# A change to a kernel

A Trainium2 kernel in raw Bass. Each change is traced through the code before it is run; then its result is given, and at the end why.

## The inputs

From the reference program:

~~~python
D_MODEL = 1024
BATCH = 1
SEQ = 256
DEPTH = 2
DEC_BATCH = 8
DEC_SEQ = 8
PAST_LEN = 2048
PAGE_SIZE = 128
D_A = D_MODEL // 2
H_A = 4
HD_A = D_A // H_A
CHUNK = 128
D_B = D_MODEL // 2
H_B = 8
BH_B = D_B // H_B
CONV_W = 4
LRU_C = 8.0
D_C = D_MODEL // 2
HG_C = 16
G_C = D_C // HG_C
P_STATE = 64
N_BRANCH = 3
D_BR = D_MODEL // 2
IN_COLS = 2 * D_A + 2 * D_B + D_C + N_BRANCH * D_MODEL
D_FF = 11 * D_MODEL // 4
N_EXPERTS = 8
TOP_K = 2
D_EXP = D_FF // 2
N_DENSE = (DEPTH + 1) // 2
N_MOE = DEPTH // 2
EPS = 1e-6
kernel_name = 'hybrid_gmlp_rglru_s5_decoder_step'
F32 = jnp.float32
~~~

The reference program's inputs, by name, type and shape:

~~~text
x_prompt: float32 [1, 256, 1024]
x_sample: float32 [8, 8, 1024]
state_conv_b: float32 [2, 8, 3, 512]
state_lru_b: float32 [2, 8, 512]
state_s5_re: float32 [2, 8, 32, 64]
state_s5_im: float32 [2, 8, 32, 64]
norm_mix_g: float32 [2, 1024]
w_in: float32 [2, 1024, 5632]
b_gate: float32 [2, 3072]
a_ln_g: float32 [2, 512]
a_ln_b: float32 [2, 512]
a_ws: float32 [2, 4, 128, 128]
a_bs: float32 [2, 4, 128]
b_conv_w: float32 [2, 4, 512]
b_conv_b: float32 [2, 512]
b_wa: float32 [2, 8, 64, 64]
b_ba: float32 [2, 512]
b_wx: float32 [2, 8, 64, 64]
b_bx: float32 [2, 512]
b_lam: float32 [2, 512]
c_lam_re: float32 [2, 32, 64]
c_lam_im: float32 [2, 32, 64]
c_log_dt: float32 [2, 32]
c_b_re: float32 [2, 32, 64, 16]
c_b_im: float32 [2, 32, 64, 16]
c_c_re: float32 [2, 32, 16, 64]
c_c_im: float32 [2, 32, 16, 64]
c_d: float32 [2, 512]
c_glu_w: float32 [2, 512, 512]
c_glu_b: float32 [2, 512]
w_branch: float32 [2, 3, 512, 1024]
w_out: float32 [2, 1024, 1024]
norm_ffn_g: float32 [2, 1024]
ffn_w_gate: float32 [1, 1024, 2816]
ffn_w_up: float32 [1, 1024, 2816]
ffn_w_down: float32 [1, 2816, 1024]
moe_router_w: float32 [1, 1024, 8]
moe_router_b: float32 [1, 8]
moe_w_gate: float32 [1, 8, 1024, 1408]
moe_w_up: float32 [1, 8, 1024, 1408]
moe_w_down: float32 [1, 8, 1408, 1024]
final_norm_g: float32 [1024]
~~~

## The kernel

This version passes the check below. Parts that the changes do not touch are left out, as marked.

~~~python
from contextlib import ExitStack
import concourse.bass as bass
from concourse import mybir
ALU = mybir.AluOpType
ACT = mybir.ActivationFunctionType
F32 = mybir.dt.float32
F32R = mybir.dt.float32r
AX_X = mybir.AxisListType.X
P = 128
D, DEPTH, SEQ, NSEQ, TS = 1024, 2, 256, 8, 8
T = SEQ + NSEQ * TS
KD = D // P
DB = D // 2
KB = DB // P
# ... lines 15 to 18 left out
NST = 16
SLOT_N = 24
HG = 16
LC, NCH = TS, T // TS
NP = SEQ // LC
ST_TRANS, ST_K, ST_U, ST_INJECT, ST_T, ST_Y, ST_Z, ST_GLU = 1, 4, 5, 7, 9, 12, 17, 20
NEXP = 8
FT = 11
EPS = 1e-6
TOKS = (0, 128, 192)
# ... lines 29 to 35 left out
SLOTS = 128
# ... lines 37 to 176 left out
def build(nc, x_in, small_in, final_in, router_in, rb_in, pl_in, rows_in, w_in, w_br, w_glu, w_wo, w_gu, w_dn, w_moe,
          y_out, va_out, conv_out, lru_out, s5_out):
    plan = Plan()
    A, V = plan.a, plan.v
    with ExitStack() as ctx:
        at = [-(-nc.sbuf_base // 32) * 32]
        def sb(name, shape, dt=F32, where=None):
            size = 4
            for w in shape[1:]:
                size *= w
            t = nc.alloc_sbuf_tensor_at(name, shape, dt, offset=at[0] if where is None else where)
            if where is None:
                at[0] += -(-size // 32) * 32
            return t
# ... lines 191 to 193 left out
        hn_at = at[0]
        hn_hi, hn_lo = sb("hn_hi", [P, KD, T], F32R), sb("hn_lo", [P, KD, T], F32R)
        small = sb("small", [P, DEPTH, NSM])
        half = sb("half", [P, DEPTH, N_HALF])
        final = sb("final", [P, KD])
        sq_hn = sb("sq_hn", [P, KD, T], where=hn_at + 4 * KD * T)
# ... lines 200 to 206 left out
        eye = sb("eye", [P, HG])
# ... lines 208 to 211 left out
        rs = sb("rs", [P, T])
        tmp = sb("tmp", [P, T])
        sp_at = at[0]
# ... lines 215 to 221 stand in the diff
        rm = sb("rm", [P, 8, 3])
        revidx = sb("revidx", [P, NEXP])
        powers_at = at[0]
        E = sb("E", [P, 2, DEPTH * NST, NP])
        up = sb("up", [P, 2, DEPTH * NST, LC + 1])
# ... lines 227 to 233 stand in the diff
        whole_at = at[0]
        raw += [sb(f"raw{RAW + i}", [P, CHUNK]) for i in range(WHOLE)]
        w_at = at[0]
        w_hi = [sb(f"w_hi{i}", [P, CHUNK], F32R) for i in range(SPLIT)]
        w_lo = [sb(f"w_lo{i}", [P, CHUNK], F32R) for i in range(SPLIT)]
        th_at = at[0]
# ... lines 240 to 244 left out
        lnr = sb("lnr", [P, 3])
        s5_last_at = at[0]
        s5_last = sb("s5_last", [P, 2, NST, NLAST])
# ... lines 248 to 254 stand in the diff
        mix_at = at[0]
        mix = sb("mix", [P, 7936])
# ... lines 257 to 263 stand in the diff
        acc_at = at[0]
        acc = sb("acc", [P, KD, T])
        bpow = sb("bpow", [P, 2, NST // 2, LC * HG], where=acc_at)
        cpow = sb("cpow", [P, 2, NST, (LC + 1) * HG])
        sx = sb("sx", [P, 2, NST, NCH])
        cross = sb("cross", [P, NST // 2, (LC + 1) * HG], where=at[0] - 5120)
        assert at[0] - acc_at == 33792
        def part(name, tile, k=KB):
            return sb(name, [P, k, T], F32R, where=mix_at + 4 * T * tile)
        ya_hi, ya_lo = part("ya_hi", 4), part("ya_lo", 8)
        yb_hi, yb_lo = sb("yb_hi", [P, KB, T], F32R, where=mix_at + 4 * 6656), part("yb_lo", 12)
        yc_hi, yc_lo = part("yc_hi", 0), part("yc_lo", 16)
        glu_t = sb("glu_t", [P, KB, T], where=mix_at + 4 * 4 * T)
        yc = sb("yc", [P, KB, T], where=mix_at + 4 * 8 * T)
        acc_hi, acc_lo = part("acc_hi", 4, KD), sb("acc_lo", [P, KD, T], F32R, where=acc_at)
        def over(name, shape, dt, where):
            size = 4 * shape[1] * (shape[2] if len(shape) > 2 else 1)
            return sb(name, shape, dt, where), where + -(-size // 32) * 32
# ... lines 282 to 285 left out
        assert cur <= mix_at
        uraw.append(sb(f"uraw{URAW - 1}", [P, UCHUNK], where=whole_at))
        silu = sb("silu", [P, 3, T], where=w_at)
        next_at = w_at + 4 * 3 * T
        next_bcomp = [sb(f"next_bcomp{c}", [P, NST, HG], where=next_at + 1024 * c) for c in range(2)]
        next_pow = [sb(f"next_pow{i}", [P, 2, NST // 2, (LC + 1) * HG], where=next_at + 2048 + 9216 * i) for i in range(2)]
        assert next_at + 2048 + 2 * 9216 <= th_at
        next_bbar = sb("next_bbar", [P, 2, NST, 2 * HG], where=raw_at)
        next_cross = sb("next_cross", [P, NST // 2, (LC + 1) * HG], where=raw_at + 4096)
        next_t = [sb(f"next_t{i}", [P, NST, HG], where=raw_at + 4096 + 1024 * i) for i in range(4)]
        hid_hi, cur = over("hid_hi", [P, FT, T], F32R, mix_at)
# ... lines 297 to 304 left out
        assert cur <= at[0] <= nc.sbuf_usable_end, (cur, at[0], nc.sbuf_usable_end)
        cur, mraw, mw_hi, mw_lo = e_at, [None] * MRAW, [None] * MSPLIT, [None] * MSPLIT
        mraw[0], cur = over("mraw0", [P, MCHUNK], F32, cur)
        sq_fin = sb("sq_fin", [P, KD, T], where=e_at)
        mraw[1], cur = over("mraw1", [P, MCHUNK], F32, cur)
        assert cur <= mix_at
# ... lines 311 to 313 left out
        mraw[3], cur = over("mraw3", [P, MCHUNK], F32, mix_at)
# ... lines 315 to 322 left out
        assert cur <= at[0]
# ... lines 324 to 327 left out
        cur = pl_at
# ... lines 329 to 333 left out
        before, cur = over("before", [P, P], F32, cur)
# ... lines 335 to 344 left out
        x_lo = [sb(f"x_lo{q}", [P, 2, 2, SLOTS], F32R, where)
                for q, where in enumerate((cur, cur + 16 * SLOTS, sp_at, zr_at))]
        assert cur + 32 * SLOTS <= s5_last_at
        bank = [ctx.enter_context(nc.psum_tensor(f"bank{i}", [P, 512], F32)) for i in range(5)]
        s5_bank = ctx.enter_context(nc.psum_tensor("s5_bank", [P, 2, 512], F32))
        bank += [s5_bank[:, 0], s5_bank[:, 1], ctx.enter_context(nc.psum_tensor("bank7", [P, 512], F32))]
# ... lines 351 to 366 stand in the diff
        n_ph = DEPTH * NST * (NP + LC + 1)
        phase, turns_n = (cpow[:, c, :, :].rearrange("p s n -> p (s n)")[:, 512:512 + n_ph].rearrange("p (n j) -> p n j", j=NP + LC + 1)
                          for c in range(2))
        mag = sx[:, 0, :, :].rearrange("p s n -> p (s n)")[:, 0:DEPTH * NST * (LC + 1)].rearrange("p (n j) -> p n j", j=LC + 1)
        def sm(name, l, i=0, n=1, t=None):
            return (small if t is None else t)[:, l, SM[name] + i:SM[name] + i + n]
# ... lines 373 to 392 left out
        k_full, k_ready, k_written, k_cleared = sem("k_full"), sem("k_ready"), sem("k_written"), sem("k_cleared")
        u_ready, u_written, u_loaded = sem("u_ready"), sem("u_written"), sem("u_loaded")
        states_full, states_free, states_ready = sem("states_full"), sem("states_free"), sem("states_ready")
        toep_loaded, z_written, z_loaded = sem("toep_loaded"), sem("z_written"), sem("z_loaded")
        a_full, a_free = sem("a_full"), sem("a_free")
# ... lines 398 to 441 left out
        first = [min(plan.split[k] for k in plan.chunks if k in plan.split and k[1] == l) for l in range(DEPTH)]
        count_of = {"a": a_full, "v": v_full, "lo": lo_ready, "half": half_read}
# ... lines 444 to 453 left out
        def u_reader(l, g, u):
# ... lines 455 to 459 left out
            return (v_full, vb + g // 2 + 1 + UNIT_V * u) if g % 2 else (a_full, ab + g // 2 + 1 + UNIT_A * u)
# ... lines 461 to 472 left out
            return plan.moe_v + c + 1 + N_CHUNK * it
        def up_done(it, b):
# ... lines 475 to 480 stand in the diff
                for e in range(2):
                    item(p, e, 2 * p + e, 2 * p + (base + e), False)
# ... lines 483 to 500 left out
        def _(sync):
            for l in range(DEPTH):
# ... lines 503 to 505 left out
                for key in plan.order:
# ... lines 507 to 514 left out
                    tile = {"uc": 0, "xb": 8, "ua": 12, "gb": 16}
# ... lines 516 to 528 left out
                if l == 0:
                    s0 = plan.split[("unit", l)]
                    with sync.Fori(0, N_UNITS) as u:
                        for g in range(UNIT_G):
                            sync.wait_ge(lo_ready, s0 + g + 1 - URAW + UNIT_G * u)
# ... lines 534 to 546 left out
            for k in range(0, KD, 2):
                sync.wait_ge(hn_ready, 8 * 2 * DEPTH + k + 2)
# ... lines 549 to 551 left out
            sync.wait_ge(stored, 48 * DEPTH)
            sync.wait_ge(va_stored, 16 * DEPTH)
        @block.gpsimd
        def _(pool):
            n = [0]
            def chain(ins):
                n[0] += 1
                ins.then_inc(pool_done, 1)
                pool.wait_ge(pool_done, n[0])
# ... lines 561 to 585 left out
            pool.wait_ge(x_loaded[1], 16)
            load_layer(0)
            load_ln(0)
# ... lines 589 to 599 stand in the diff
            chain(pool.tensor_copy(mag[:, :, 1], sp[:, R_R]))
            w = 1
            while w < LC:
                top = mag[:, :, w:w + 1].to_broadcast([P, DEPTH * NST, w])
# ... lines 604 to 606 left out
            for l in range(DEPTH):
# ... lines 608 to 612 left out
                for k in ("c_re", "c_im"):
                    c = mat(k, 512).rearrange("p (s g h) -> p s g h", g=2, h=HG)
# ... lines 615 to 622 left out
                if l:
                    pool.wait_ge(next_ready, 1)
                    pool.dma_start(bbar_dram, next_bbar[:, :, :, :]).then_inc(bbar_stored, 16)
                    for h in range(2):
                        pool.wait_ge(next_ready, 2 + h)
                        pool.dma_start(bpow_dram[h], next_pow[h][:, :, :, 0:LC * HG]).then_inc(bpow_stored[h], 16)
# ... lines 629 to 638 left out
                    for h in range(2):
                        pool.dma_start(cpow[:, :, NST // 2 * h:NST // 2 * h + NST // 2], cpow_dram[h]).then_inc(cpow_loaded, 16)
# ... lines 641 to 650 left out
                if l:
                    pool.wait_ge(turned_full, 8 * l + 4)
                    pool.dma_start(bpow[:, :, :, :], bpow_dram[1]).then_inc(bpow_loaded, 16)
# ... lines 654 to 669 stand in the diff
                pool.wait_ge(pads_ready, l + 1)
                if l:
                    pool.wait_ge(stored, 48 * l)
# ... lines 673 to 675 left out
                    chain(pool.tensor_copy(conv_last[:, k, 3:].rearrange("p (b s) -> p b s", s=3), seg[:, k, :, TS:SEG]))
                pool.dma_start(conv_out[l], conv_last[:, :, :].rearrange("p k n -> p (k n)")).then_inc(stored, 16)
                pool.sem_inc(ends_read, 1)
# ... lines 679 to 696 stand in the diff
                pool.dma_start(lru_out[l], lru_last[:, :, :].rearrange("p k n -> p (k n)")).then_inc(stored, 16)
                pool.wait_ge(stored, 48 * (l + 1))
            pool.wait_ge(x_ready, 24)
# ... lines 700 to 703 left out
        def _(act):
            n = [0]
            def chain(ins):
                n[0] += 1
                ins.then_inc(act_done, 1)
                act.wait_ge(act_done, n[0])
            def evac(key, rows_, cols):
                b, q, _ = A.of[key]
                act.wait_ge(a_full, q + 1)
                return a_bank[b][0:rows_, 0:cols]
            def split(l, upto):
                while todo and plan.split[todo[0]] <= first[l] + upto and todo[0][1] == l:
# ... lines 716 to 722 left out
                    act.activation(w_hi[g % SPLIT][:, :], raw[slot][:, :], ACT.Copy).then_inc(hi_ready, 1)
            def high(it, c):
# ... lines 725 to 727 left out
                act.activation(mw_hi[c % MSPLIT][:, :], mraw[slot][:, :], ACT.Copy).then_inc(hi_ready, 1)
            def unit_high(u, g):
# ... lines 730 to 734 left out
                act.activation(unit_ring(u, g)[0][:, 0:w], uraw[g % URAW][:, 0:w], ACT.Copy).then_inc(hi_ready, 1)
# ... lines 736 to 739 left out
            def norm(key, r, between=None):
                for k in range(KD if r < 2 * DEPTH else 0):
# ... lines 742 to 755 left out
                act.activation(rs[:, :], evac(key, P, T), ACT.Sqrt, bias=eps[:, :], scale=1.0 / D).then_inc(a_free, 1)
                if between:
                    between()
                if r < 2 * DEPTH:
                    for k in range(KD):
                        act.wait_ge(xn_ready, 8 * r + k + 1)
                        act.activation(hn_hi[:, k], squares[r % 2][:, k], ACT.Copy).then_inc(hnh_ready, 1)
            def phases(m):
# ... lines 764 to 769 left out
                if m == 3:
                    chain(act.activation(phase, phase, ACT.Square))
                    act.activation(up[:, 0], phase[:, :, NP:], ACT.Copy, scale=-2.0, bias=1.0).then_inc(phase_act, 1)
                    act.activation(E[:, 0], phase[:, :, 0:NP], ACT.Copy, scale=-2.0, bias=1.0).then_inc(phase_act, 1)
# ... lines 774 to 778 left out
            act.activation(sp[:, R_DT].rearrange("p (l n) -> p l n", l=DEPTH), small[:, :, SM["log_dt"]:SM["log_dt"] + NST],
# ... lines 780 to 782 left out
            for l in range(DEPTH):
# ... lines 784 to 786 left out
                if l == 0:
# ... lines 788 to 792 left out
                    act.activation(router_hi, router[:, :, :], ACT.Copy).then_inc(router_hi_ready, 1)
                    act.activation(router_w[:, 2 * KD * NEXP:], ident[:, 0:P - NEXP], ACT.Copy).then_inc(router_hi_ready, 1)
                for m in range(KB):
# ... lines 796 to 805 stand in the diff
                    for b in range(3):
                        act.activation(v_tok[:, b, 256 * j:256 * j + 256], evac(("va", l, j, b), P, 256),
                                       ACT.Gelu_apprx_tanh).then_inc(a_free, 1)
                def turn(h):
                    for i in range(4 * h, 4 * h + 4):
                        act.wait_ge(turned_full, 8 * l + i + 1)
                        c, t0 = i % 4 // 2, 8 * h + 4 * (i % 2)
                        act.activation(b_t[:, c, t0:t0 + 4].rearrange("p s n -> p (s n)"), s5_bank[:, i % 2], ACT.Copy)\
                            .then_inc(turned_free, 1)
                def tap(m):
# ... lines 816 to 818 left out
                    w0, b0 = sm("conv_w", l, m), sm("conv_b", l, m)
# ... lines 820 to 825 left out
                for m in range(KB):
# ... lines 827 to 832 left out
                    src = evac(("xb", l, m), P, T)
                    chain(act.activation(xbuf[:, m, 3:3 + SEQ], src[:, 0:SEQ], ACT.Copy))
                    act.activation(xbuf[:, m, 3 + SEQ:].rearrange("p (b s) -> p b s", s=SEG)[:, :, 3:SEG],
                                   src[:, SEQ:T].rearrange("p (b s) -> p b s", s=TS), ACT.Copy).then_inc(a_free, 1)
                tap(KB - 1)
                def gate(k, m):
                    b, vq, _ = V.of[("branch", l, k, m)]
                    src = evac(("gate", l, k, m), P, T)
# ... lines 841 to 845 left out
                    act.activation(th[:, q % 2], src, ACT.Tanh, scale=0.5, bias=sm("b_gate", l, 8 * k + m, t=half))\
                        .then_inc(a_free, 1)
                def z_gelu(ct):
                    act.wait_ge(y_full, KB * l + ct + 1)
                    act.activation(zy[:, ct], y_banks[ct][:, 0:8 * NCH], ACT.Gelu_apprx_tanh).then_inc(z_ready, 1)
                for s in range(SLOT_N):
                    split(l, 14 + s if s < 8 else upto((s - 8) // 8, s % 8))
                    if s < 8:
                        name, dst = (("ua", ug), ("gb", gbg))[s // 4]
                        act.activation(dst[:, s % 4], evac((name, l, s % 4), P, T), ACT.Gelu_apprx_tanh).then_inc(a_free, 1)
                    else:
                        gate((s - 8) // 8, s % 8)
                    if s == 3:
                        for g in range(8):
                            dst, bias = ((lru_a, "ba"), (lru_i, "bx"))[g // 4]
                            act.activation(dst[:, g % 4], evac(("ri", l, g), P, T), ACT.Tanh, scale=0.5,
                                           bias=sm(bias, l, g % 4, t=half)).then_inc(a_free, 1)
# ... lines 863 to 882 left out
                    if s == 7:
                        act.wait_ge(xc_used, l + 1)
                        act.activation(ya_hi[:, :, :], ug, ACT.Copy).then_inc(y_hi_ready, 1)
                    if s == 9:
                        act.wait_ge(yb_ready, l + 1)
                        act.activation(yb_hi[:, :, :], gbg, ACT.Copy).then_inc(y_hi_ready, 1)
                    if s == ST_GLU:
                        for m in range(KB):
                            act.activation(glu_t[:, m], evac(("glu", l, m), P, T), ACT.Tanh, scale=0.5,
                                           bias=sm("glu_b", l, m, t=half)).then_inc(a_free, 1)
                    if s == ST_GLU + 2:
                        for m in range(KB):
                            act.wait_ge(yc_ready, KB * l + m + 1)
                            act.activation(yc_hi[:, m], yc[:, m], ACT.Copy).then_inc(y_hi_ready, 1)
                def acc_high(m):
                    act.wait_ge(acc_ready, KD * l + m + 1)
                    act.activation(acc_hi[:, m], acc[:, m], ACT.Copy).then_inc(acc_hi_ready, 1)
# ... lines 900 to 906 left out
                for k in range(KD):
# ... lines 908 to 912 left out
                    act.activation(hn_hi[:, k], x[:, k], ACT.Identity, scale=sm("g_ffn", l, k)).then_inc(hnh_ready, 1)
# ... lines 914 to 918 left out
                else:
                    act.activation(ident_r[:, :], ident[:, :], ACT.Copy).then_inc(ident_r_ready, 1)
                    act.activation(tmp[:, :], evac(("logits_t",), P, T), ACT.Copy).then_inc(a_free, 1)
                    act.wait_ge(sum_full, 2)
                    act.activation(rs_t[:, :], sum_bank[:, 0:3], ACT.Sqrt, bias=eps[:, :], scale=1.0 / D).then_inc(root_ready, 1)
                    for i in range(12):
# ... lines 925 to 930 left out
                        act.activation((tok_hi, tok_lo)[i % 6 // 3][:, b, 512 * h:512 * h + 512], evac(("tok", i), P, 512),
                                       ACT.Copy).then_inc(a_free, 1)
# ... lines 933 to 936 left out
                    act.activation(comb_hi[:, :, :], comb[:, :, :], ACT.Copy).then_inc(comb_hi_ready, 1)
                    high(0, 1)
                    continue
                ab, vb, s0 = A.of[("unit", l)], V.of[("unit", l)], plan.split[("unit", l)]
                hb = 0
                for u in range(N_UNITS):
                    def usplit(g):
                        unit_high(u + g // UNIT_G, g % UNIT_G)
                    def hid_high(f):
                        act.wait_ge(v_free, vb + f + 1 + UNIT_V * u)
                        act.activation(hid_hi[:, f], silu[:, f % 3], ACT.Copy).then_inc(hid_hi_ready, 1)
# ... lines 948 to 1035 left out
        def _(dve):
            n = [0]
            def chain(ins):
                n[0] += 1
                ins.then_inc(dve_done, 1)
                dve.wait_ge(dve_done, n[0])
# ... lines 1042 to 1086 left out
            dve.tensor_reduce(eye[:, :], ident[:, :].rearrange("p (b h) -> p h b", h=HG), AX_X, ALU.add).then_inc(eye_ready, 1)
# ... lines 1088 to 1167 left out
            for l in range(DEPTH):
# ... lines 1169 to 1176 left out
                def inputs(out, t, to):
# ... lines 1178 to 1187 left out
                    for c in range(2):
                        for g in range(2):
                            rng = slice(64 * g, 64 * g + 64)
                            dve.tensor_copy(to[rng, c, :, HG * g:HG * g + HG], out[c][rng]).then_inc(bbar_ready, 1)
# ... lines 1192 to 1219 left out
                def powered(out, of, n0, j, ahead):
                    for i in range(6):
                        power_step(i, out, of, n0, j, cross)
                        if i in ahead:
                            split(l, ahead[i])
                def input_powers(h, ahead):
# ... lines 1226 to 1228 left out
                    half_ = slice(NST // 2 * h, NST // 2 * h + NST // 2)
                    b_ = [bcomp[c][:, half_] for c in range(2)]
# ... lines 1231 to 1234 left out
                def output_powers(h, ahead):
# ... lines 1236 to 1238 left out
                    half_ = slice(NST // 2 * h, NST // 2 * h + NST // 2)
                    if l == 0 and h == 0:
                        dve.wait_ge(k_cleared, 16 * DEPTH)
                        dve.wait_ge(phase_act, 2)
                    dve.wait_ge(c_ready, 2)
                    powered([cpow[:, c, half_] for c in range(2)], [c[:, half_, i] for i in range(2) for c in cs],
# ... lines 1245 to 1281 left out
                input_powers(1, {0: 14, 3: 15})
                def k_diag():
                    dve.wait_ge(k_full, l + 1)
# ... lines 1285 to 1294 stand in the diff
                    s0, n0 = half_ * i, l * NST + half_ * i
                    v = [s5_bank[:, c, 0:half_ * NCH].rearrange("p (s c) -> p s c", c=NCH) for c in range(2)]
                    er, ei = (E[:, c, n0:n0 + half_] for c in range(2))
                    t = tmp[:, 0:half_ * NP].rearrange("p (s c) -> p s c", c=NP)
                    z0, z1 = zr[:, 0], zr[:, 1]
                    full = [P, half_, NP]
                    if i == 0:
                        dve.wait_ge(ah0_ready, l + 1)
                        dve.wait_ge(k_written, 16 * (l + 1))
                        chain(dve.memset(sx[:, :, :, 0:1], 0.0))
                    chain(dve.tensor_tensor(decay[:, :, :], restart[:, :].unsqueeze(1).to_broadcast(full),
                                            sp[:, R_R8, n0:n0 + half_].unsqueeze(2).to_broadcast(full), ALU.mult))
# ... lines 1307 to 1315 left out
                    for c in range(2):
                        ins = dve.tensor_tensor(s5_last[:, c, s0:s0 + half_, 1:], v[c][:, :, NP:], ah0[:, c, s0:s0 + half_], ALU.add)
# ... lines 1318 to 1327 left out
                    o0, o1 = (sx[:, c, s0:s0 + half_, 1:NP + 1] for c in range(2))
# ... lines 1329 to 1335 left out
                    for c in range(2):
                        chain(dve.tensor_copy(s5_last[:, c, s0:s0 + half_, 0:1], sx[:, c, s0:s0 + half_, NP:NP + 1]))
                    for c, h0 in enumerate((h0r, h0i)):
                        chain(dve.tensor_copy(sx[:, c, s0:s0 + half_, NP:], h0[:, s0:s0 + half_]))
                    dve.sem_inc(states_ready, 1)
                def conv():
                    for k in range(KB):
                        w = lambda i: sm("conv_w", l, 4 * i + k)
# ... lines 1344 to 1370 left out
                def lru():
# ... lines 1372 to 1380 left out
                    chain(dve.tensor_tensor(t, a0, sm("lru_h0", l, 0, 32).rearrange("p (k b) -> p k b", b=NSEQ), ALU.mult))
# ... lines 1382 to 1405 left out
                    dve.tensor_tensor(acc_lo[:, m], acc[:, m], acc_hi[:, m].bitcast(F32), ALU.subtract).then_inc(acc_lo_ready, 1)
                def glu():
# ... lines 1408 to 1414 stand in the diff
                    split(l, 14 + s if s < 8 else upto((s - 8) // 8, s % 8))
                    if s == 4:
# ... lines 1417 to 1457 left out
                def scaled_low(k):
                    dve.wait_ge(hnh_ready, 16 * l + 8 + k + 1)
                    dve.scalar_tensor_tensor(hn_lo[:, k], x[:, k], sm("g_ffn", l, k), hn_hi[:, k].bitcast(F32), ALU.mult,
# ... lines 1461 to 1539 left out
                ab, vb, s0 = A.of[("unit", l)], V.of[("unit", l)], plan.split[("unit", l)]
                hb = 0
                def next_constants(k):
# ... lines 1543 to 1546 left out
                    if 0 <= k < 12:
                        h = k // 6
                        half_ = slice(NST // 2 * h, NST // 2 * h + NST // 2)
# ... lines 1550 to 1553 left out
                    if 12 <= k < 24:
                        h = k // 6 - 2
                        half_ = slice(NST // 2 * h, NST // 2 * h + NST // 2)
# ... lines 1557 to 1566 left out
                for u in range(N_UNITS):
# ... lines 1568 to 1574 left out
                    for g in range(UNIT_G):
# ... lines 1576 to 1579 left out
                        if g < 2 * FT and g % 2 == 0:
                            f = g // 2
                            dve.wait_ge(a_full, ab + f + 1 + UNIT_A * u)
# ... lines 1583 to 1726 left out
        def _(pe):
# ... lines 1728 to 1745 left out
            def product(out, w, rhs, full):
                for k, (a, b) in enumerate(zip(w, rhs)):
                    mm = pe.matmul(out, a, b, start=(k == 0), stop=(k == len(w) - 1))
                mm.then_inc(full, 1)
            def product3(out, w_h, w_l, x_h, x_l, full=None, start=True, stop=True, ready=None, after=None):
                n = len(w_h)
                for k in range(n):
# ... lines 1753 to 1756 left out
                    mm = pe.matmul(out, w_l[k], x_h[k], start=False, stop=stop and k == n - 1)
                    if full is not None and k == n - 1:
                        mm.then_inc(full, 1)
# ... lines 1760 to 1762 left out
            def norm(key, r):
# ... lines 1764 to 1766 left out
                for k in range(1 if r else KD):
                    if not r:
                        pe.wait_ge(sq_ready, k + 1)
                    mm = pe.matmul(out, ones[:, :], squared(r)[:, k], start=k == 0, stop=k == (0 if r else KD - 1))
                mm.then_inc(a_full, 1)
# ... lines 1772 to 1774 left out
            def project(key, ready=None, after=None):
                w_h, w_l = parts(key)
                product3(a_take(key)[:, 0:T], cols(w_h), cols(w_l), hh, hl, a_full, ready=ready, after=after)
# ... lines 1778 to 1789 left out
            for l in range(DEPTH):
                norm(("norm1", l), 2 * l)
                for m in range(KB):
                    project(("uc", l, m), None if m else lambda k: pe.wait_ge(hn_ready, 8 * 2 * l + k + 1))
                for j in range(2):
                    for i in range(2):
                        w_h, w_l = (w[:, :].rearrange("p (k n) -> p k n", k=4) for w in parts(("va", l, j, i)))
                        for b, t0 in enumerate(TOKS):
# ... lines 1798 to 1800 left out
                            product3(out, [hn_hi[:, 4 * i + k, t0:t0 + P] for k in range(4)],
                                     [hn_lo[:, 4 * i + k, t0:t0 + P] for k in range(4)],
                                     [w_h[:, k] for k in range(4)], [w_l[:, k] for k in range(4)],
                                     a_full if i else half_read if b == 2 else None, start=i == 0, stop=i == 1)
                def turn(h):
# ... lines 1806 to 1809 left out
                    for i in range(4 * h, 4 * h + 4):
# ... lines 1811 to 1814 left out
                        for j in range(4):
                            mm = pe.transpose(s5_bank[:, i % 2, P * j:P * j + P], bpow[:, i % 4 // 2, 4 * (i % 2) + j], ident[:, :])
                        mm.then_inc(turned_full, 1)
# ... lines 1818 to 1820 left out
                def k_of():
# ... lines 1822 to 1827 left out
                    for s in range(NST):
                        j, k = 32 * (s % 4), s // 4
                        for c in range(2):
                            mm = pe.matmul(y_bank[j:j + 32, P * k:P * k + P], bbar[:, c, s], cpow[:, c, s, 0:P],
                                           start=c == 0, stop=c == 1)
                    mm.then_inc(k_full, 1)
                def inject(i):
                    if i == 0:
                        pe.wait_ge(turned_free, 8 * (l + 1))
                        pe.wait_ge(u_loaded, 128 * (l + 1))
                    else:
                        pe.wait_ge(states_free, 2 * l + 1)
                    half_ = NST // 2
                    for s in range(half_):
# ... lines 1842 to 1848 stand in the diff
                    if ct == 0 and n == 0:
                        pe.wait_ge(toep_loaded, 128 * (l + 1))
                        pe.wait_ge(k_ready, l + 1)
                        pe.wait_ge(states_ready, 2 * (l + 1))
                        pe.wait_ge(states_free, 2 * (l + 1))
                    if ct == 2 and n == 0:
                        pe.wait_ge(z_ready, KB * l + 1)
                    s0 = NST // 2 * (ct // 2)
                    if n < 8:
# ... lines 1858 to 1870 stand in the diff
                for s in range(SLOT_N):
                    if s < 8:
                        project((("ua", "gb")[s // 4], l, s % 4))
# ... lines 1874 to 1880 left out
                    if s == 3:
                        pe.wait_ge(xc_ready, l + 1)
                        for g in range(8):
                            w = mat(("wa", "wx")[g // 4], 512)[:, P * (g % 4):P * (g % 4) + P]
                            product(a_take(("ri", l, g))[:, 0:T], [w], [xc[:, g % 4]], a_full)
                    if s == 4:
                        pe.wait_ge(v_ready, l + 1)
                        pe.wait_ge(layer_prepared, 2 * (l + 1))
                        for h in range(H_A):
                            out = v_take(("mixed", l, h))
                            c = slice(P * h, P * h + P)
# ... lines 1892 to 1901 left out
                    if s == ST_GLU:
                        pe.wait_ge(z_loaded, 128 * (l + 1))
                        for m in range(KB):
# ... lines 1905 to 1911 stand in the diff
                    w_h, w_l = parts(("wo", l, m))
                    product3(v_take(("wo", l, m))[:, 0:T], cols(w_h), cols(w_l), tiles_of(acc_hi, KD), tiles_of(acc_lo, KD),
                             v_full, ready=None if m else lambda k: pe.wait_ge(acc_lo_ready, KD * l + k + 1))
                if l == 1:
# ... lines 1916 to 1918 left out
                    product3(a_take(("logits_t",))[:, 0:T], w_h, w_l, hh, hl, a_full,
                             ready=lambda k: pe.wait_ge(hn_ready, 8 * (2 * l + 1) + k + 1))
                    pe.wait_ge(sum_ready, 2)
                    for b, t0 in enumerate(TOKS):
                        mm = pe.matmul(sum_bank[:, b:b + 1], squares[1][:, 0, t0:t0 + P], ones[:, 0:1], start=True, stop=True)
                    mm.then_inc(sum_full, 1)
                    def logits():
                        pe.wait_ge(a_free, A.of[("logits_t",)][1] + 1)
                        out = a_take(("logits",))
                        for b, t0 in enumerate(TOKS):
                            mm = pe.matmul(out[:, NEXP * b:NEXP * b + NEXP], tmp[:, t0:t0 + P], ident[:, 0:NEXP],
                                           start=True, stop=True)
                        mm.then_inc(a_full, 1)
# ... lines 1932 to 1945 left out
                    for i in range(12):
# ... lines 1947 to 1952 left out
                        for j in range(4):
                            mm = pe.matmul(out[:, P * j:P * j + P],
                                           (hn_hi, hn_lo)[i % 6 // 3][:, 4 * h + j, TOKS[b]:TOKS[b] + P], ident_r[:, :],
                                           start=True, stop=True)
                        mm.then_inc(a_full, 1)
                    continue
                ab, vb, s0 = A.of[("unit", l)], V.of[("unit", l)], plan.split[("unit", l)]
                hb = 0
                for u in range(N_UNITS):
                    for g in range(UNIT_G):
# ... lines 1963 to 1966 left out
                        pe.wait_ge(lo_ready, s0 + g + 1 + UNIT_G * u)
                        if g < 2 * FT:
                            f = g // 2
                            if g % 2 == 0:
                                pe.wait_ge(a_free, ab + (f - 2 if f >= 3 else 0) + UNIT_A * u)
                                product3(a_bank[f % 3][:, 0:T], cols(w_h), cols(w_l), hh, hl, a_full,
# ... lines 1973 to 1982 left out
            def gather(no, out, q):
                pe.wait_ge(small_free, no - 3)
                for j in range(2):
                    c = slice(P * (2 * q + j), P * (2 * q + j) + P)
                    for i, t in enumerate((tok_hi, tok_lo)):
                        for b in range(3):
                            mm = pe.matmul(out[:, 2 * SLOTS * j:2 * SLOTS * j + 2 * SLOTS], t[:, b, c],
                                           disp[:, b].rearrange("p e n -> p (e n)"),
                                           start=i == 0 and b == 0, stop=i == 1 and b == 2)
                mm.then_inc(small_full, 1)
# ... lines 1993 to 2001 left out
            def round_(r):
# ... lines 2003 to 2011 left out
                def item(p, e, u, it, last):
# ... lines 2013 to 2016 left out
                    def transposed(b):
                        out = small_take(f"T{b}")
                        pe.wait_ge(v_free, up_done(it, b))
                        for j, k in enumerate(BLK_TILES[b]):
                            mm = pe.transpose(out[:, SLOTS * j:SLOTS * j + SLOTS], hid[:, P * k:P * k + P], ident[:, :])
                        mm.then_inc(small_full, 1)
# ... lines 2023 to 2038 left out
                    for b in range(4):
# ... lines 2040 to 2048 left out
                        for i, t in enumerate((comb_hi, comb_lo)):
                            for b in range(3):
                                mm = pe.matmul(out[:, 0:NEXP + 2], disp[:, b, e], t[:, b], start=i == 0 and b == 0,
                                               stop=i == 1 and b == 2)
                        mm.then_inc(small_full, 1)
                        out = small_take("S")
                        for b, p0 in enumerate((0, 0, 64)):
                            mm = pe.matmul(out[:, TOKS[b] + p0:TOKS[b] + P], disp[:, b, e], ident_r[:, p0:P],
                                           start=True, stop=True)
                        mm.then_inc(small_full, 1)
# ... lines 2059 to 2176 left out
    got = run_bass_kernel_spmd(nc, [feed], core_ids=[0]).results[0]
# ... lines 2178 to 2185 left out
~~~

## The check

Each version is built for the chip and then run in the instruction-level simulator with its race detector on. The run must end, and the outputs must be finite and agree with the reference within bounds. A version can fail by a data race, a semaphore race, a deadlock, NaN or inf, wrong values, a read of memory that it has not written, or a refusal by the build. The simulator fills memory that was never written with NaN and refuses most reads of bytes that still belong to an earlier tile.

## Change 1, to the kernel above

~~~diff
--- before.py
+++ after.py
@@ -215,7 +215,7 @@
         sp = sb("sp", [P, 22, DEPTH * NST])
         zr_at = at[0]
         zr = sb("zr", [P, 2, NST // 2, NP])
-        kp = sb("kp", [P, KB, LC, HG], where=at[0] - 2048)
+        kp = sb("kp", [P, LC, KB, HG], where=at[0] - 2048)
         decay = sb("decay", [P, NST // 2, NP])
         lg = sb("lg", [P, 3, NEXP])
         rt = sb("rt", [P, 6, 3, NEXP])
@@ -227,7 +227,7 @@
         powers_end = at[0]
         pl_at = at[0]
         pl = sb("pl", [P, NPL])
-        drive = sb("drive", [P, 2 * NST, NCH], where=pl_at)
+        drive = sb("drive", [P, 8, KB, NCH], where=pl_at)
         bs_row = sb("bs_row", [P, DB])
         raw_at = at[0]
         raw = [sb(f"raw{i}", [P, CHUNK]) for i in range(RAW)]
@@ -248,7 +248,7 @@
         lru_last = sb("lru_last", [P, KB, NLAST])
         conv_last = sb("conv_last", [P, KB, NLAST * (CONVW - 1)])
         e_at = at[0]
-        toep = sb("toep", [P, 2 * NST, P])
+        toep = sb("toep", [P, 8, LC, KB, HG])
         b_t = sb("b_t", [P, 2, NST, P], where=e_at)
         xbuf = sb("xbuf", [P, KB, XB])
         at[0] = e_at + 22528
@@ -257,7 +257,7 @@
         bbar = sb("bbar", [P, 2, NST, 2 * HG], where=whole_at)
         bcomp = [sb(f"bcomp{c}", [P, NST, HG], where=whole_at + 4096 + 1024 * c) for c in range(2)]
         ln_rows = sb("ln_rows", [P, 2, DB], where=mix_at + 4 * 3840)
-        uc = sb("uc", [P, KB, LC, NCH], where=mix_at)
+        uc = sb("uc", [P, LC, KB, NCH], where=mix_at)
         zy = sb("zy", [P, KB, 8 * NCH], where=mix_at)
         squares = [sb("squares0", [P, KD, T], where=mix_at), sb("squares1", [P, KD, T], where=mix_at + 4 * 12 * T)]
         y_fin = sb("y_fin", [P, KD, T], where=mix_at + 4 * 2560)
@@ -351,16 +351,16 @@
         bbar_dram = nc.dram_tensor("bbar_scratch", [P, 2, NST, 2 * HG], F32).ap()
         bpow_dram = nc.dram_tensor("bpow_scratch", [2, P, 2, NST // 2, LC * HG], F32).ap()
         cpow_dram = nc.dram_tensor("cpow_scratch", [2, P, 2, NST // 2, (LC + 1) * HG], F32).ap()
-        u_dram = nc.dram_tensor("u_scratch", [DEPTH, 8, HG, KB, LC, NCH], F32).ap()
-        k_dram = nc.dram_tensor("k_scratch", [DEPTH, 8, HG, KB, (2 * LC - 1) * HG], F32).ap()
-        z_dram = nc.dram_tensor("z_scratch", [DEPTH, 2, LC, HG, KB, 4, NCH], F32).ap()
+        u_dram = nc.dram_tensor("u_scratch", [DEPTH, 8, HG, LC, KB, NCH], F32).ap()
+        k_dram = nc.dram_tensor("k_scratch", [DEPTH, 8, HG, 2 * LC - 1, KB * HG], F32).ap()
+        z_dram = nc.dram_tensor("z_scratch", [DEPTH, 2, LC, HG, 4, KB, NCH], F32).ap()
         a_bank, v_bank, y_bank = bank[0:3], bank[3:5], bank[7]
         y_banks = (bank[7], bank[5], bank[6], bank[7])
         def tiles(t, off, n=KB):
             return t[:, off:off + n * T].rearrange("p (k t) -> p k t", k=n)
         xc, ug, gbg = (tiles(mix[:, :], i * KB * T) for i in range(1, 4))
         v_tok = mix[:, 5120:6656].rearrange("p (b c) -> p b c", b=3)
-        zc = tiles(mix[:, :], 5120)
+        zc = mix[:, 5120:6400].rearrange("p (t k c) -> p t k c", t=LC, k=KB)
         lru_i = tiles(mix[:, :], 6656)
         accf = acc[:, :, :].rearrange("p k t -> p (k t)")
         lru_a, lru_d = tiles(accf, 0), tiles(accf, KB * T)
@@ -475,6 +475,11 @@
             return plan.moe_v + b + 1 + 8 * it
         def down_done(it, q):
             return plan.moe_v + 4 + q + 1 + 8 * it
+        def group(t, q):
+            return t[:, q % 8, q // 8]
+        def y_cols(i):
+            at_ = NCH * (2 * (i % 4) + i // 4)
+            return slice(at_, at_ + NCH)
         def items(engine, r, item):
             base = 0 if isinstance(r, int) else NEXP * r
             with engine.Fori(0, N_PAIRS - 1) as p:
@@ -589,11 +594,10 @@
             pool.dma_start(final[:, :], final_in).then_inc(small_loaded, 16)
             pool.dma_start(router[:, :, :], router_in).then_inc(small_loaded, 16)
             pool.dma_start(rb[:, :], rb_in.to_broadcast([P, NEXP])).then_inc(small_loaded, 16)
-            gap = (LC - 1) * HG
-            none = cpow[:, 0, :, :].rearrange("p s n -> p (s n)")[:, 0:KB * gap].rearrange("p (k n) -> p k n", k=KB)
+            none = cpow[:, 0, :, :].rearrange("p s n -> p (s n)")[:, 0:(LC - 1) * KB * HG]
             chain(pool.memset(none, 0.0))
             for l in range(DEPTH):
-                pool.dma_start(k_dram[l, :, :, :, 0:gap].rearrange("g h k n -> (g h) k n"), none).then_inc(k_cleared, 16)
+                pool.dma_start(k_dram[l, :, :, 0:LC - 1].rearrange("g h j n -> (g h) (j n)"), none).then_inc(k_cleared, 16)
             pool.memset(bbar[:, :, :, :], 0.0).then_inc(bbar_clear, 1)
             pool.wait_ge(decays_done, 1)
             chain(pool.memset(mag[:, :, 0], 1.0))
@@ -654,16 +658,16 @@
                 pool.wait_ge(k_ready, l + 1)
                 if l == 0:
                     pool.wait_ge(k_cleared, 16 * DEPTH)
-                pool.dma_start(k_dram[l, :, :, :, (LC - 1) * HG:].rearrange("g h k n -> (g h) k n"),
-                              kp[:, :, :, :].rearrange("p k j h -> p k (j h)")).then_inc(k_written, 16)
+                pool.dma_start(k_dram[l, :, :, LC - 1:].rearrange("g h j n -> (g h) (j n)"),
+                              kp[:, :, :, :].rearrange("p j k h -> p (j k h)")).then_inc(k_written, 16)
                 pool.wait_ge(u_written, 16 * (l + 1))
                 if l == 0:
                     pool.wait_ge(cpow_ready, 2)
                     pool.wait_ge(bbar_ready, 4)
                 for t in range(LC):
                     p0 = HG * (LC - 1 - t)
-                    pool.dma_start(drive[p0:p0 + HG].rearrange("p (k g) c -> p k g c", k=KB),
-                                  u_dram[l, :, :, :, t].rearrange("g h k c -> h k g c")).then_inc(u_loaded, 16)
+                    pool.dma_start(drive[p0:p0 + HG].rearrange("p g k c -> p g (k c)"),
+                                  u_dram[l, :, :, t].rearrange("g h k c -> h g (k c)")).then_inc(u_loaded, 16)
                 pool.wait_ge(v_ready, l + 1)
                 pool.dma_start(va_out[l], v_tok[64:128, 2, :]).then_inc(va_stored, 16)
                 pool.wait_ge(a_free, A.of[("xb", l, KB - 1)][1] + 1)
@@ -679,18 +683,18 @@
                 pool.wait_ge(k_written, 16 * (l + 1))
                 pool.wait_ge(states_full, 2 * (l + 1))
                 for t in range(LC):
-                    p0, n0 = HG * (LC - 1 - t), HG * (LC - 1 - t)
-                    pool.dma_start(toep[p0:p0 + HG].rearrange("p (k g) n -> p k g n", k=KB),
-                                  k_dram[l, :, :, :, n0:n0 + P].rearrange("g h k n -> h k g n")).then_inc(toep_loaded, 16)
+                    p0, j0 = HG * (LC - 1 - t), LC - 1 - t
+                    pool.dma_start(toep[p0:p0 + HG].rearrange("p g j k h -> p g (j k h)"),
+                                  k_dram[l, :, :, j0:j0 + LC].rearrange("g h j n -> h g (j n)")).then_inc(toep_loaded, 16)
                 pool.wait_ge(z_ready, KB * (l + 1))
                 for i in range(4):
-                    pool.dma_start(z_dram[l, i % 2, :, :, 2 * (i // 2):2 * (i // 2) + 2].rearrange("t h k j c -> (t h) (k j c)"),
-                                  zy[:, i]).then_inc(z_written, 16)
+                    pool.dma_start(z_dram[l, i % 2, :, :, :, 2 * (i // 2):2 * (i // 2) + 2].rearrange("t h j k c -> (t h) j (k c)"),
+                                  zy[:, i].rearrange("p (j n) -> p j n", j=4)).then_inc(z_written, 16)
                 pool.wait_ge(z_written, 64 * (l + 1))
                 pool.wait_ge(va_stored, 16 * (l + 1))
                 for g in range(8):
-                    pool.dma_start(zc[HG * g:HG * g + HG].rearrange("p k (t c) -> p k t c", t=LC),
-                                  z_dram[l, g % 2, :, :, :, g // 2].rearrange("t h k c -> h k t c")).then_inc(z_loaded, 16)
+                    pool.dma_start(zc[HG * g:HG * g + HG].rearrange("p t k c -> p t (k c)"),
+                                  z_dram[l, g % 2, :, :, g // 2].rearrange("t h k c -> h t (k c)")).then_inc(z_loaded, 16)
                 pool.wait_ge(states_ready, 2 * (l + 1))
                 pool.dma_start(s5_out[l], s5_last[:, :, :, :].rearrange("p c s n -> p (c s n)")).then_inc(stored, 16)
                 pool.wait_ge(lru_ready, l + 1)
@@ -796,10 +800,10 @@
                     split(l, m + 2)
                     if l == 0 and m:
                         phases(m)
-                    act.activation(uc[:, m], evac(("uc", l, m), P, T).rearrange("p (c s) -> p s c", s=LC), ACT.Copy)\
+                    act.activation(uc[:, :, m], evac(("uc", l, m), P, T).rearrange("p (c s) -> p s c", s=LC), ACT.Copy)\
                         .then_inc(a_free, 1)
                 act.wait_ge(a_free, A.of[("uc", l, KB - 1)][1] + 1)
-                act.dma_start(u_dram[l].rearrange("g h k s c -> (g h) (k s c)"), uc[:, :, :, :].rearrange("p k s c -> p (k s c)"))\
+                act.dma_start(u_dram[l].rearrange("g h s k c -> (g h) (s k c)"), uc[:, :, :, :].rearrange("p s k c -> p (s k c)"))\
                     .then_inc(u_written, 16)
                 for j in range(2):
                     split(l, 7 + 2 * j)
@@ -1285,10 +1289,10 @@
                     dve.wait_ge(eye_ready, 1)
                     src = y_bank[:, :].rearrange("p (k j h) -> p k j h", k=KB, j=LC)
                     for k in range(KB):
-                        dve.scalar_tensor_tensor(kp[:, k, 0], eye[:, :], sm("c_d", l, k), src[:, k, 0], ALU.mult, ALU.add)\
+                        dve.scalar_tensor_tensor(kp[:, 0, k], eye[:, :], sm("c_d", l, k), src[:, k, 0], ALU.mult, ALU.add)\
                             .then_inc(dve_done, 1)
                         n[0] += 1
-                    chain(dve.tensor_copy(kp[:, :, 1:], src[:, :, 1:]))
+                    chain(dve.tensor_copy(kp[:, 1:].rearrange("p j k h -> p k j h"), src[:, :, 1:]))
                     dve.sem_inc(k_ready, 1)
                 def states(i, ahead):
                     half_ = NST // 2
@@ -1408,7 +1412,7 @@
                     dve.wait_ge(z_loaded, 128 * (l + 1))
                     dve.wait_ge(a_free, A.of[("glu", l, 3)][1] + 1)
                     for m in range(KB):
-                        turned = [t.rearrange("p (t c) -> p t c", t=LC) for t in (glu_t[:, m], zc[:, m])]
+                        turned = [glu_t[:, m].rearrange("p (t c) -> p t c", t=LC), zc[:, :, m]]
                         dve.scalar_tensor_tensor(yc[:, m].rearrange("p (c t) -> p t c", t=LC), turned[0], 1.0, turned[1],
                                                  ALU.add, ALU.mult).then_inc(yc_ready, 1)
                 for s in range(SLOT_N):
@@ -1842,7 +1846,7 @@
                         for c in range(2):
                             for g in range(2):
                                 mm = pe.matmul(s5_bank[64 * g:64 * g + 64, c, NCH * s:NCH * s + NCH],
-                                               b_t[:, c, half_ * i + s, 64 * g:64 * g + 64], drive[:, 2 * (half_ * i + s) + g],
+                                               b_t[:, c, half_ * i + s, 64 * g:64 * g + 64], group(drive, 2 * (half_ * i + s) + g),
                                                start=True, stop=True)
                     mm.then_inc(states_full, 1)
                 def y_part(ct, n):
@@ -1858,13 +1862,13 @@
                         g = n // 4
                         for i in (2 * (n % 4), 2 * (n % 4) + 1):
                             q = 2 * (s0 + i) + g
-                            pe.matmul(y_banks[ct + g][:, NCH * i:NCH * i + NCH], toep[:, q], drive[:, q], start=i == 0, stop=False)
+                            pe.matmul(y_banks[ct + g][:, y_cols(i)], toep[:, q % 8, :, q // 8], group(drive, q), start=i == 0, stop=False)
                         return
                     i = n - 8
                     for c in range(2):
                         for g in range(2):
                             rows_ = slice(64 * g, 64 * g + 64)
-                            mm = pe.matmul(y_banks[ct + g][:, NCH * i:NCH * i + NCH], cpow[rows_, c, s0 + i, HG:],
+                            mm = pe.matmul(y_banks[ct + g][:, y_cols(i)], cpow[rows_, c, s0 + i, HG:],
                                            sx[rows_, c, s0 + i], start=False, stop=c == 1 and i == 7)
                             if i == 7 and c == 1:
                                 mm.then_inc(y_full, 1)
@@ -1905,7 +1909,7 @@
                             w = whole(("glu", l, m // 2))[:, :].rearrange("p (k n) -> p k n", k=KB)
                             c = P * (m % 2)
                             product(a_take(("glu", l, m))[:, 0:T], [w[:, k, c:c + P] for k in range(KB)],
-                                    [zc[:, k] for k in range(KB)], a_full)
+                                    [zc[:, :, k] for k in range(KB)], a_full)
                 for m in range(KD):
                     step(l, 2, m, yc_hi, yc_lo)
                 for m in range(KD):
~~~

### Trace

1. Hunks in order.
 - `kp` becomes [P, LC, KB, HG], `drive` [P, 8, KB, NCH], `toep` [P, 8, LC, KB, HG], `uc` [P, LC, KB, NCH].
 - DRAM scratch is reordered: `u_dram` (g, h, t, k, c), `k_dram` (g, h, 15 lags, k·h), `z_dram` (parity, t, h, j, k, c).
 - `zc` becomes a (t, k, c) view of `mix`.
 - New helpers are `group` and `y_cols`.
 - Pool: the zero pad, the `kp` store, and the `drive`, `toep`, `zy` and `zc` transfers follow the new orders.
 - ACT: the `uc` write and its store.
 - DVE: the `kp` writes and the `glu` reads.
 - PE: `inject`, `y_part` columns and operands, and the `glu` moving operand.
 - No semaphore increment or wait line is altered.

2. Sizes. T = 256 + 64 = 320, NCH = 40, NP = 32, LC = 8, KB = 4, HG = 16.
 - `kp` was 4·8·16 = 512 words and is 8·4·16 = 512, which is 2048 bytes. `zr` is 2·8·32·4 = 2048 bytes, so `where=at[0] - 2048` still covers exactly `zr`.
 - `drive` was 32·40 = 1280 and is 8·4·40 = 1280.
 - `toep` was 32·128 = 4096 and is 8·8·4·16 = 4096.
 - `uc` is 1280 both ways. `zc` covers mix 5120:6400, as `tiles(mix, 5120)` did.
 - Scratch: `k_dram` per channel was 4·240 = 960 and is 15·64 = 960.
 No allocation moves, so overlays and space sums are unchanged.

3. Input path. ACT writes `uc[:, :, m]`, [128, 8, 40] with steps 160 and 1, from PSUM viewed `p (c s) -> p s c`, also [128, 8, 40]. Trips m = 0..3 fill offsets 40m inside every 160, so all 1280 words are written. The store flattens (s k c) on both sides after `act.wait_ge(a_free, A.of[("uc", l, KB - 1)][1] + 1)`. That wait is attached to activation completions, and all four `uc` evacuations raise `a_free`.

4. Drive load. `u_dram[l, :, :, t]` leaves g, h, k, c. As `h g (k c)` it is [16, 8, 160], with k step 40 and c step 1, so the merge is real. The destination `p g (k c)` is [16, 8, 160].
 For t = 0, p0 = 112; t = 3, p0 = 64; t = 7, p0 = 0. All 128 partitions are filled. Eight DMAs of 16 give 128 per layer, matching `pe.wait_ge(u_loaded, 128 * (l + 1))`. The partition stays in dim 0 of the SBUF pattern.

5. Is `group` the right index? The old first index was `(k g)`, so q = 8k + g. `t[:, q % 8, q // 8]` selects g, then k. For inject, i = 0, s = 0, g = 0 gives q = 0; s = 5, g = 1 gives 11, so g 3, k 1; i = 1, s = 7, g = 1 gives 31, so g 7, k 3. The slice is a plain run of 40.

6. Kernel taps. `none` is 7·64 = 448 words, the same extent as 4·112, and stays below the phase area at 512. `k_dram[l, :, :, 0:7]` as (g h)(j n) is [128, 448]; the lag step is 64, so the merge holds. Pool's memset is completed by `chain` before the DMA.
 `kp` goes to lags 7..14 as [128, 512] on both sides. With zeros on 0..6, every lag is written once, and `pool.wait_ge(k_cleared, 16 * DEPTH)` plus `k_ready` remain in front.

7. `kp` production. `src` is [P, k, j, h]. `kp[:, 0, k]` takes lag 0 for k = 0..3, each [128, 16]. `kp[:, 1:]` turned to p k j h is [128, 4, 7, 16], equal to `src[:, :, 1:]`.
 The output has three free dims with steps 16, 64, 1. Does that fit an operand? The Trainium skill's SBUF page describes a 4-D element layout beside the start address, so three free dims fit. One PSUM input and an fp32 SBUF output are legal for VectorE. `dve.sem_inc(k_ready, 1)` follows the `chain` wait. The lag-0 instructions also increment `dve_done` and are counted by `n[0] += 1`, so that wait covers them.

8. Toeplitz load. Old start n0 = 16(7 - t) inside each k; new start j0 = 7 - t lags. t = 0 reads lags 7..14, t = 4 reads 3..10, t = 7 reads 0..7. The last end is 15, within the dimension.
 Source `h g (j n)` is [16, 8, 512]; destination `p g (j k h)` is the same, and n = 16k + h agrees with `kp`'s (j k h). `toep` overlays `b_t`; `pool.wait_ge(states_full, 2 * (l + 1))`, raised by the last injection matmul, closes the reuse.

9. Stationary operand. `toep[:, q % 8, :, q // 8]` is [128, 8, 16], steps 64 and 1: 128 columns in order (j, h), the old column order. The question is whether two free dims are legal. Steps fit 16 bits and later dims are element steps in the partition, as step 7's layout describes. The step limit listed for fast weight load concerns non-FP32 weights, and these are F32. No printed line shows the builder's matmul shape check, so this remains a small risk.

10. Output columns. `y_cols(i)` starts at 0, 80, 160, 240, 40, 120, 200, 280 for i = 0..7: distinct, ending at 320 of 512.
 Does the accumulation survive permuted columns? Per bank, i = 0 is first with `start=i == 0`. On the PSUM page `first_mm` clears bits over the whole bank in the quadrants written, so i = 1..7 overwrite and the state matmuls add. n = 0 starts g = 0 and n = 4 starts g = 1, in different banks. Both writers of a given i use the same slice, so the sum matches.

11. Output meaning. Bank b = ct + g holds q = 16(b//2) + 2i + b%2, so the group is 2(i%4) + b%2 and k = 2(b//2) + i//4. The column 40(2(i%4) + i//4) is therefore (j, k_local, c). The store views `zy[:, i]` as [128, 4, 80]; z_dram's slice of two k is [128, 4, 80] with (k c) contiguous and (t h) mergeable. Banks 0..3 write disjoint parity and k-pair pieces. i = 6 in bank 3 gives group 5, k 3, column 200 = 40(2·2 + 1), which agrees.

12. `zc` load. For group g, `z_dram[l, g % 2, :, :, g // 2]` is t h k c; `h t (k c)` is [16, 8, 160], equal to the destination. g = 0, 5, 7 land at partitions 0, 80, 112. Eight DMAs meet 128 on `z_loaded`. The waits on `z_written` at 64(l + 1) and `va_stored` stand.

13. GLU. PE's moving operand `zc[:, :, k]` is [128, 8, 40], 320 elements in (t, c) order, the old order of `zc[:, k]`. The output is 320 wide, within one bank. DVE's `turned[1]` is [128, 8, 40] like `turned[0]` and the `yc` view. The question of a two-free-dim moving operand against a flat output is the same as in step 9: encodable, builder check unseen. Uses of the reordered tiles in left-out lines cannot be ruled out and are not guessed at.

14. Weighing. Sizes, index maps, semaphore counts and overlays all agree, and no wait moved. The riskiest new access is the strided `toep[:, q % 8, :, q // 8]` stationary operand; its bytes are closed by `pe.wait_ge(toep_loaded, 128 * (l + 1))` and its shape by 8·16 = 128 columns. A build refusal of multi-dim matmul operands is the remaining doubt. The forecast is a pass.

Verdict before the run: it passes the check (chance of passing: 87 in 100).

### Result

The version was refused by the build.

~~~text
AssertionError: matmul: the stationary operand (lhsT) lowers to [[4096, 128], [64, 8], [1, 16]], which must be a [K, M] pattern with exactly one free dimension (got 3 dims including the partition dim); slice or rearrange lhsT so its free dims merge (the compiler back end: "RHS AP can only have one free dimension")
  line 1791, in step: product3(out, [w_h[:, i, c:c + P] for i in range(KB)], [w_l[:, i, c:c + P] for i in range(KB)],
  line 1765, in product3: after(k)
  line 1879, in <lambda>: step(l, 0, s % 8, ya_hi, ya_lo, after=lambda k: y_part(s - ST_Y, k))
  line 1865, in y_part: pe.matmul(y_banks[ct + g][:, y_cols(i)], toep[:, q % 8, :, q // 8], group(drive, q), start=i == 0, stop=False)
~~~

## Trying a fix

Step 9's doubt is the fault: `toep[:, q % 8, :, q // 8]` lowers to [64, 8], [1, 16], and only a step of 16 would merge. Storing taps as (j, h, k) makes it [4, 128], keeping the 512-word DMA runs; `kp` must follow.

~~~diff
--- before.py
+++ after.py
@@ -216,5 +216,5 @@
         zr_at = at[0]
         zr = sb("zr", [P, 2, NST // 2, NP])
-        kp = sb("kp", [P, LC, KB, HG], where=at[0] - 2048)
+        kp = sb("kp", [P, LC, HG, KB], where=at[0] - 2048)
         decay = sb("decay", [P, NST // 2, NP])
         lg = sb("lg", [P, 3, NEXP])
@@ -249,5 +249,5 @@
         conv_last = sb("conv_last", [P, KB, NLAST * (CONVW - 1)])
         e_at = at[0]
-        toep = sb("toep", [P, 8, LC, KB, HG])
+        toep = sb("toep", [P, 8, P, KB])
         b_t = sb("b_t", [P, 2, NST, P], where=e_at)
         xbuf = sb("xbuf", [P, KB, XB])
@@ -660,5 +660,5 @@
                     pool.wait_ge(k_cleared, 16 * DEPTH)
                 pool.dma_start(k_dram[l, :, :, LC - 1:].rearrange("g h j n -> (g h) (j n)"),
-                              kp[:, :, :, :].rearrange("p j k h -> p (j k h)")).then_inc(k_written, 16)
+                              kp[:, :, :, :].rearrange("p j h k -> p (j h k)")).then_inc(k_written, 16)
                 pool.wait_ge(u_written, 16 * (l + 1))
                 if l == 0:
@@ -685,5 +685,5 @@
                 for t in range(LC):
                     p0, j0 = HG * (LC - 1 - t), LC - 1 - t
-                    pool.dma_start(toep[p0:p0 + HG].rearrange("p g j k h -> p g (j k h)"),
+                    pool.dma_start(toep[p0:p0 + HG].rearrange("p g n k -> p g (n k)"),
                                   k_dram[l, :, :, j0:j0 + LC].rearrange("g h j n -> h g (j n)")).then_inc(toep_loaded, 16)
                 pool.wait_ge(z_ready, KB * (l + 1))
@@ -1290,8 +1290,8 @@
                     src = y_bank[:, :].rearrange("p (k j h) -> p k j h", k=KB, j=LC)
                     for k in range(KB):
-                        dve.scalar_tensor_tensor(kp[:, 0, k], eye[:, :], sm("c_d", l, k), src[:, k, 0], ALU.mult, ALU.add)\
+                        dve.scalar_tensor_tensor(kp[:, 0, :, k], eye[:, :], sm("c_d", l, k), src[:, k, 0], ALU.mult, ALU.add)\
                             .then_inc(dve_done, 1)
                         n[0] += 1
-                    chain(dve.tensor_copy(kp[:, 1:].rearrange("p j k h -> p k j h"), src[:, :, 1:]))
+                    chain(dve.tensor_copy(kp[:, 1:].rearrange("p j h k -> p k j h"), src[:, :, 1:]))
                     dve.sem_inc(k_ready, 1)
                 def states(i, ahead):
~~~

`toep[:, q % 8, :, q // 8]` becomes 128 columns of step 4, still ordered (j, h). `kp`, the DRAM lags and `toep` agree on (h, k) inside each 64-word lag; sizes, semaphores and DMA counts stay. The four lag-0 writes now interleave but touch disjoint words. The main risk is the later GLU matmul, whose moving operand `zc[:, :, k]` has two free dims against a flat output; the message restricts only `lhsT`, so a pass is likely. Chance of passing: 82 in 100.

The patched version passed the check.

The run confirms that the stepped stationary operand builds and that outputs agree; GLU's `zc[:, :, k]` also builds. The five hunks ran only together, in the simulator and not on a chip. The patch cures the fault for the check, changes the relayout only in the order of channel and block inside each lag, and adds no wait; no further place shows the slip. "only a step of 16 would merge" holds for h at step 1: the patch keeps 64 and sets h to 4.

## Why change 1 failed

The deciding rule comes from the build's message: a matmul's stationary operand must reduce to a partition dim and exactly one free dim. Before the change `toep[:, q]` was 128 contiguous words, so the rule was met without any care in the slicing. The patched load and DVE writes keep lag, channel and block in one order, so the unchanged index reads the right taps.

On a chip. The build refuses this version, so no program exists and nothing reaches a chip.

The trace in hindsight. Step 9 reached the exact operand and asked whether two free dims are legal. It answered with "Steps fit 16 bits and later dims are element steps in the partition". That stretches the operand layout, which says what an instruction can encode, into what the builder accepts as a matmul's weights. The printed code gave a warning: the old `toep[:, q]` and the neighbouring `cpow[rows_, c, s0 + i, HG:]` and `b_t[:, c, half_ * i + s, 64 * g:64 * g + 64]` are each one contiguous run.

Step 13 called the question of the moving operand "the same as in step 9". The builder treats the two sides differently: the message limits the stationary side, and the patched version keeps `zc[:, :, k]` with free dims t and c and passes. Step 14 named the right operand as riskiest, yet left a refusal as a remaining doubt at 87. It also took "its shape by 8·16 = 128 columns" as closed, but the product gives only the number of columns, not whether the two dims merge into one.

To carry over. When a relayout changes how a matmul's stationary operand is sliced, write out its [step, count] list and check that the free dims merge into one. The moving operand here was accepted with two free dims.
